# A change to a kernel

A Trainium2 kernel in raw Bass. Each change is traced through the code before it is run; then its result is given, and at the end why.

## The inputs

From the reference program:

~~~python
D_MODEL = 2048
BATCH = 1
SEQ = 256
DEPTH = 2
HEAD_DIM = 128
N_HEADS_A = D_MODEL // HEAD_DIM
N_KV_A = 4
ROT_DIM = HEAD_DIM // 4
IDX_HEADS = 16
IDX_DIM = 64
IDX_ROT = IDX_DIM // 4
TOPK_MAX = 256
N_HEADS_B = D_MODEL // HEAD_DIM
N_KV_B = 4
BLOCK_Q = 128
PLE_DIM = 256
ROPE_THETA = 500000.0
LN_EPS = 1e-5
N_A_LAYERS = DEPTH // 2
N_B_LAYERS = DEPTH - N_A_LAYERS
ALPHA = (2.0 * DEPTH) ** 0.25
BETA = (8.0 * DEPTH) ** -0.25
WIDTH_A = N_HEADS_A * HEAD_DIM
KVW_A = N_KV_A * HEAD_DIM
SPLITS_A = tuple(int(c) for c in np.cumsum([WIDTH_A, KVW_A, KVW_A, WIDTH_A, IDX_HEADS * IDX_DIM, IDX_DIM]))
COLS_A = WIDTH_A + 2 * KVW_A + WIDTH_A + IDX_HEADS * IDX_DIM + IDX_DIM + IDX_HEADS
WIDTH_B = N_HEADS_B * HEAD_DIM
KVW_B = N_KV_B * HEAD_DIM
DEPTH_2 = 1
MIX_WIDTH = D_MODEL
MLA_WIDTH = D_MODEL // 2
HGRN_WIDTH = MIX_WIDTH - MLA_WIDTH
MLA_HEADS = 8
MLA_V_DIM = MLA_WIDTH // MLA_HEADS
MLA_NOPE_DIM = 128
MLA_ROPE_DIM = 64
MLA_Q_RANK = D_MODEL // 4
N_MOD = 6
def setup_inputs(seed=0):
    out = dict(first_inputs(seed))
    for name, value in second_inputs(seed + 1).items():
        if name != "x":
            out[name + "_2"] = value
    return out
def setup_inputs(seed=0):
    import zlib
    import numpy as np
    out = dict(_drawn_inputs(seed))
    spreads = {}
    factors = {'b_mod_2': 3.718,
     'post_mix_g_2': 4.153,
     'pre_mlp_g_2': 4.052,
     'post_mlp_g_2': 4.531,
     'q_norm_g_2': 8.0,
     'kv_norm_g_2': 8.0,
     'hgrn_norm_g_2': 18.612,
     'hgrn_lb_logits_fwd_2': 4.75,
     'hgrn_lb_logits_bwd_2': 4.359}
    for name, (base, spread) in spreads.items():
        noise = np.random.default_rng([zlib.crc32(name.encode()), seed]).standard_normal(out[name].shape)
        drawn = base * np.exp(spread * noise) if base else spread * noise
        out[name] = __import__('jax').numpy.asarray(drawn.astype(out[name].dtype))
    for name, factor in factors.items():
        out[name] = (out[name] * factor).astype(out[name].dtype)
    return out
~~~

## The kernel

This version passes the check below. Parts that the changes do not touch are left out, as marked.

~~~python
from collections import defaultdict, namedtuple
from contextlib import ExitStack
import concourse.bass as bass
from concourse import mybir
F32 = mybir.dt.float32
F32R = mybir.dt.float32r
I32 = mybir.dt.int32
U8 = mybir.dt.uint8
ACT = mybir.ActivationFunctionType
ALU = mybir.AluOpType
AXX = mybir.AxisListType.X
P = 128
RB = 2
T = RB * P
D = 2048
KT = D // P
HD = 128
# ... lines 18 to 30 left out
HH = 8
LEVELS = 8
BH, STEPS = 2, 12
BATCHES = HH // BH
def turned_at(n):
# ... lines 36 to 38 left out
    return b + 1 if n % STEPS == STEPS - 1 and b + 1 < BATCHES else None
# ... lines 40 to 89 left out
    at, slots, counts, before = 0, [], [], []
# ... lines 91 to 101 left out
    return slots, counts, before, sorted((last[k], k) for k in range(4))
# ... lines 103 to 115 left out
    slots, before, last = [], [], [-1] * (RING + len(SPARE_SLOTS))
# ... lines 117 to 137 left out
    lead = LEAD[st.mods[u]]
    if lead[j + 1] > lead[j]:
        return st.t0[u] + lead[j], quarter_at(st, u, j) + 1
    return None
class Lane:
    def __init__(self, eng, step):
        self.eng, self.step = eng, step
        self.base, self.n = {}, defaultdict(int)
    def at(self, key="step"):
        return self.base.get(key, 0) + self.n[key]
    def did(self, ins):
        ins.then_inc(self.step, 1)
        self.n["step"] += 1
    def sync(self):
        self.eng.wait_ge(self.step, self.at())
    def link(self, ins):
        self.did(ins)
        self.sync()
    def loop(self, count, per, body, first=0):
        if count == 1:
            body(first)
            return
        if count <= 0:
            return
        start = {k: self.at(k) for k in set(per) | set(self.n)}
        with self.eng.Fori(0, count) as i:
            self.base = {k: start[k] + i * per[k] if per.get(k) else start[k] for k in start}
            self.n = defaultdict(int)
            body(i + first if first else i)
            got = {k: n for k, n in self.n.items() if n}
            assert got == {k: n for k, n in per.items() if n}, f"a turn counts {got}"
        self.base = {}
        self.n = defaultdict(int, {k: start[k] + count * per.get(k, 0) for k in start})
def heads_three_deep(lane, per, turn, count, unroll):
    def head(i, j):
        return unroll * i + j, j % unroll, i + j // unroll
    def three(i, j):
        return [head(i, j + 2 - back) for back in range(3)]
    turn(head(0, 0), None, None)
    turn(head(0, 1), head(0, 0), None)
    turns = (count - 2) // unroll
    def body(i):
        for j in range(unroll):
            turn(*three(i, j))
    lane.loop(turns, per, body)
    for j in range(unroll * turns, count):
        turn(*[head(0, j + 2 - back) if j + 2 - back < count else None for back in range(3)])
def heads_in_turn(turn, count):
    for i in range(count + 2):
        turn(*[h if 0 <= h < count else None for h in (i, i - 1, i - 2)])
def kind(x, n):
    return x[:, BH * T * n:BH * T * n + BH * T]
# ... lines 190 to 195 stand in the diff
def span_products(m, i):
    return m.h_f[:] if i == 0 else m.h_p[:, 1024 - (2048 >> i):1024 - (1024 >> i)]
def build(nc, d, out):
    ctx = ExitStack()
    with ctx:
        m = memory(nc, ctx, d, out)
        block = ctx.enter_context(nc.Block())
        @block.sync
        def _(eng):
            sync_program(nc, eng, m, d, out)
        @block.gpsimd
        def _(eng):
            pool_program(nc, eng, m, d)
        @block.scalar
        def _(eng):
            scalar_program(nc, eng, m, d)
        @block.vector
        def _(eng):
            vector_program(nc, eng, m, d)
        @block.tensor
        def _(eng):
            tensor_program(nc, eng, m, d)
def memory(nc, ctx, d, out):
    m = Names()
    def sb(name, shape, dt=F32):
        return ctx.enter_context(nc.sbuf_tensor(name, shape, dt))
    def ps(name, shape):
        return ctx.enter_context(nc.psum_tensor(name, shape, F32))
    def sem(name):
        return ctx.enter_context(nc.semaphore(name))
    arena = nc.alloc_sbuf_tensor("arena", [P, WORDS], F32)
    base = nc.lookup_mloc(arena).addr
    def at(name, word, shape, dt=F32):
        n = 1
        for x in shape[1:]:
            n *= x
        assert word + (n // 4 if dt == U8 else n) <= WORDS, (name, word + n)
        return nc.alloc_sbuf_tensor_at(name, shape, dt, offset=base + 4 * word)
    raw_words = 4 * 4 * 512
    raw_arena = nc.alloc_sbuf_tensor("raw", [P, 4, 2048], F32)
    raw_base = nc.lookup_mloc(raw_arena).addr
    m.raw = raw_arena
    def at_raw(name, word, shape, dt=F32):
        n = 1
        for x in shape[1:]:
            n *= x
        assert word + n <= raw_words, (name, word + n)
        return nc.alloc_sbuf_tensor_at(name, shape, dt, offset=raw_base + 4 * word)
    m.hi, m.lo = sb("w_high", [P, RING, 2048], F32R), sb("w_low", [P, RING, 2048], F32R)
    m.xx = sb("x_high_and_low", [P, KT, 2, T], F32R)
    m.xh, m.xl = m.xx[:, :, 0, :], m.xx[:, :, 1, :]
    m.const = sb("const", [P, NCONST])
# ... lines 248 to 284 left out
    m.a_l1 = at("a_logits_1", 18432, [P, NH, 2 * HD])
# ... lines 286 to 296 left out
    m.b_z11 = at("b_scores_11", 15360, [P, NH * HD])
# ... lines 298 to 304 left out
    m.pv = at("proj_hi", 8192, [P, RB, 1024])
    m.h_l0 = at("h_bound_logits", 14336, [P, 2, 2, 1024])
    m.h_t = at("h_one_minus", 20736, [P, RB, 512])
    m.h_w = at("h_decayed", 10240, [P, 4 * BH * T])
    m.h_f = at("h_forget_t", 12288, [P, 2 * BH * T])
    m.h_p = at("h_span_products", 13312, [P, 2 * BH * T])
    m.h_qt = at("h_q_t", 14336, [P, BH * T])
    m.h_ks = at("h_k_sum", 14848, [P, BH * T])
    m.h_at = at("h_weights_t", 15360, [P, 2, 2, BH, RB, P])
    m.h_op = at("h_operands", 17408, [P, 2, 2 * BH * T])
# ... lines 315 to 331 left out
    m.a_pt = [at("a_probs_t_0", 4096 + 6224, [P, 3, GROUP * HD]), at("a_probs_t_1", 16544, [P, 3, GROUP * HD])]
    m.a_og = at("a_out_gated", 1792, [P, 2, RB, GROUP * HD])
    m.b_sp = [at(f"b_softplus_{c}", w, [P, 2, GROUP * HD]) for c, w in enumerate((19712, 21248, 18176, 14336))]
    m.b_sp2 = [at(f"b_softplus_late_{c}", w, [P, GROUP * HD]) for c, w in enumerate((20736, 22272, 19200, 17408))]
    m.b_og = at("b_out_gated", 20736, [P, 2, RB, GROUP * HD])
    m.h_mask = at("h_level_masks", 22784, [P, LEVELS - 1, P], U8)
# ... lines 338 to 346 left out
    m.tu = ps("aside", [P, 4, 512])
# ... lines 348 to 458 left out
    m.s_h_sq = sem("h_squared")
# ... lines 460 to 463 left out
    m.s_h_a0 = sem("h_own_weights")
# ... lines 465 to 467 left out
    m.s_h_k1 = sem("h_keys")
# ... lines 469 to 484 left out
    m.s_h_red = sem("h_level_chosen")
    m.s_h_o = sem("h_o")
    m.s_h_oc = sem("h_oc")
# ... lines 488 to 514 left out
def scores(m, c):
    w = GROUP * HD
    return m.pb[:, :, 1024 + w * c:1024 + w * c + w], m.b_z11[:, w * c:w * c + w]
def logits(m, c):
    w = GROUP * HD
# ... lines 520 to 526 left out
def sync_program(nc, sp, m, d, out):
# ... lines 528 to 538 left out
    def load_unit(name, u, after=()):
# ... lines 540 to 573 left out
    bring(m.h_mask[:], d.level_masks.rearrange("p (a b) -> p a b", a=LEVELS - 1), m.s_h_consts)
# ... lines 575 to 654 left out
def scalar_program(nc, act, m, d):
# ... lines 656 to 747 left out
    def index_aside(b):
# ... lines 749 to 752 left out
        if 0 <= t < IDX_PAIRS:
            if t >= 2:
                act.wait_ge(m.s_a_idx_done, t - 1)
            for hh, bank in enumerate((m.t[:, 1, 0:384], m.u[:, 1, 0:384])):
                act.wait_ge(m.s_a_dots, t + 1)
                act.activation(m.a_rl[:, t % 2, hh], bank, ACT.Relu, scale=IDX_D ** -0.5 * IDX_H ** -0.5).then_inc(m.s_a_relu, 1)
# ... lines 759 to 763 left out
    def exps(c):
        act.wait_ge(m.s_a_nmax, c + 1)
        lg0, lg1 = logits(m, c)
        for hh in range(GROUP):
            for rb, x in enumerate((lg0[:, hh], lg1[:, hh])):
                act.activation(x, x, ACT.Exp, bias=m.a_nm[:, c, rb, hh:hh + 1], accum_out=m.a_sum[:, c, rb, hh:hh + 1]).then_inc(m.s_a_p, 1)
    def a_scores_aside(b):
# ... lines 771 to 774 left out
        if 0 <= t < PAIRS:
            act.wait_ge(m.s_a_z, t + 1)
            for hh, bank in enumerate((m.t[:, 1], m.u[:, 1])):
                h = HD * (2 * t + hh)
                act.activation(m.pa[:, 0, h:h + HD], bank[:, 0:HD], ACT.Copy, scale=HD ** -0.5).then_inc(m.s_a_zc, 1)
                act.activation(m.a_l1[:, 2 * t + hh], bank[:, HD:3 * HD], ACT.Copy, scale=HD ** -0.5).then_inc(m.s_a_zc, 1)
# ... lines 781 to 787 left out
    def head_high(bank, h):
        return act.activation(m.xh[:, bass.ds(h, 1), :].rearrange("p k t -> p (k t)"), m.t[:, bank, T:2 * T], ACT.Copy)
# ... lines 790 to 811 left out
        gemm(name_out, nothing, late=2)
# ... lines 813 to 847 left out
    def scores_aside(b):
# ... lines 849 to 852 left out
        if 0 <= t < PAIRS:
            act.wait_ge(m.s_b_z, t + 1)
            for hh, bank in enumerate((m.t[:, 1], m.u[:, 1])):
                h = HD * (2 * t + hh)
                act.activation(m.pb[:, :, 1024 + h:1024 + h + HD], bank[:, 0:T].rearrange("p (r e) -> p r e", r=RB), ACT.Copy, scale=HD ** -0.5)\
                   .then_inc(m.s_b_zc, 1)
                act.activation(m.b_z11[:, h:h + HD], bank[:, T:384], ACT.Copy, scale=HD ** -0.5).then_inc(m.s_b_zc, 1)
# ... lines 860 to 893 left out
    group_high(0, m.s_b_ogt, m.s_b_xh)
    weights(2)
    weights(3)
    group_high(1, m.s_b_ogt, m.s_b_xh)
    gate = PLAN["b_gate"]
    act.wait_ge(m.s_g_free[1], (gate.s0 + gate.units) // 2 + 1)
    last_gates = m.pb[:, :, 3072 + 1536:3072 + 2048]
    act.activation(last_gates, last_gates, ACT.Silu).then_inc(m.s_b_gate3, 1)
    group_high(2, m.s_b_ogt, m.s_b_xh)
    group_high(3, m.s_b_ogt, m.s_b_xh)
    high_unit("b_out", 0, [3])
    norm_and_embed("b_out", "ple1", 1)
    def last_gate():
        st = PLAN["ple1"]
        act.activation(m.ple_s[:, 1, 1], product(st, 1, 1)[:, 1], ACT.Sigmoid).then_inc(m.s_g_free[1], 1)
    rows_in("c_f", last_gate)
    act.wait_ge(m.s_res_stored, 16)
    def forget(st, i, k):
        keep(m.pf, 0, ACT.Sigmoid)(st, i, k)
        if i == 1:
            act.wait_ge(m.s_h_lb, k + 1)
            act.activation(m.h_l0[:, k, 0], m.h_l0[:, k, 0], ACT.Sigmoid).then_inc(m.s_h_lbs, 1)
    gemm("c_f", forget, late=1)
    high_unit("c_hq", 0, [3])
    gemm("c_hq", keep(m.pq, 0), late=2)
    def heads_slot(n):
        b, step = divmod(n, STEPS)
        t = turned_at(n)
        if t is not None:
            act.wait_ge(m.s_h_tr, t + 1)
            if t:
                act.wait_ge(m.s_h_am, LEVELS * t)
            forget = m.g[:, 2:4].rearrange("p h (d t) -> p d h t", d=2)
            act.activation(m.h_qt[:], m.u[:, 0], ACT.Copy).then_inc(m.s_h_qc, 1)
            act.activation(m.h_f[:].rearrange("p (d h t) -> p d h t", d=2, h=BH), forget, ACT.Copy).then_inc(m.s_h_fc, 1)
            keys = m.h_w[:].rearrange("p (d h t) -> p d h t", d=4, h=BH)[:, 0:4:3]
            act.activation(keys, forget, ACT.Identity, scale=-1.0, bias=1.0).then_inc(m.s_h_k1, 1)
        if step == 3:
            act.wait_ge(m.s_h_dg, b + 1)
            act.activation(m.h_at[:, b % 2, 0].rearrange("p h b t -> p (h b t)"), m.u[:, 1], ACT.Copy).then_inc(m.s_h_a0, 1)
        i = step - 2
        if 0 <= i < LEVELS - 1:
            half, k = 1 << i, (LEVELS - 1) * b + i
            act.wait_ge(m.s_h_mul, LEVELS * b + i + 1)
            if i == 0:
                act.wait_ge(m.s_h_k1, b + 1)
            if k >= 2:
                act.wait_ge(m.s_h_am, products_before(k - 2) + 1)
            for n, (left, right) in enumerate(((0, 3), (1, 2))):
                operand = kind(m.h_op[:, k % 2], n).rearrange("p (s a e) -> p s a e", a=2, e=half)
                act.activation(operand, crossed(m.h_w, left, right, half), ACT.Copy).then_inc(m.s_h_op, 1)
        if step == 10:
# ... lines 946 to 952 stand in the diff
               .then_inc(m.s_h_oc, 1)
            for i in range(BH):
                h = BH * b + i
                for rb in range(RB):
                    act.activation(m.pf[:, rb, HD * h:HD * h + HD], bank[:, T * i + P * rb:T * i + P * rb + P], ACT.Square, accum_out=m.h_ms[:, rb, h:h + 1])\
                       .then_inc(m.s_h_sq, 1)
    def by_rows(name, first, tile, func, col, slots, ahead):
        st, done = PLAN[name], first
        for u in range(st.units):
            for j in range(4):
                if j == 3:
                    if func == ACT.Silu:
                        slots(8 * (done + u) + 6)
                    for rb in range(RB):
                        if rb == 0:
                            act.wait_ge(m.s_r_done, done + u + 1)
                        else:
                            act.wait_ge(m.s_w_used, 4 * (st.g0 + u) + 8)
                        act.activation(tile[:, rb, col + st.width * u:col + st.width * (u + 1)], m.g[:, rb, 0:st.width], func).then_inc(m.s_r_free[rb], 1)
                        if rb == 0 and func != ACT.Silu:
                            slots(8 * (done + u) + 6)
                    slots(8 * (done + u) + 7)
                else:
                    for rb in range(RB):
                        slots(8 * (done + u) + 2 * j + rb)
                ahead(u, j)
    def ahead_of(name):
        st = PLAN[name]
        def ahead(u, j):
            if j == 0:
                high_unit(name, u, [3])
            elif u + 1 < st.units:
                high_unit(name, u + 1, [j - 1])
            elif (name, j) != ("c_hg", 3):
                high_unit(st.next, 0, [j - 1])
        return ahead
    act.wait_ge(m.s_h_consts, 64)
# ... lines 990 to 996 stand in the diff
    def with_norm(n):
        if n == STEPS * BATCHES - 1:
            latent_high(0)
            latent_high(1)
        heads_slot(n)
        if n == MLA_STD_SLOT:
            std(0, 2 * RB)
    by_rows("c_mla", 2, m.pm, ACT.Copy, 0, heads_slot, ahead_of("c_mla"))
    by_rows("c_hg", 4, m.pg, ACT.Silu, 0, with_norm, ahead_of("c_hg"))
    latent_high(2)
    high_unit("uq", 0, [2])
    uq, ukv = PLAN["uq"], PLAN["ukv"]
    def h_std(heads, n):
        act.wait_ge(m.s_h_ms1, n)
        act.activation(m.h_r[:, :, heads], m.h_ms[:, :, heads], ACT.Sqrt).then_inc(m.s_h_std, 1)
    h_std(slice(0, HH - BH), 1)
    h_std(slice(HH - BH, HH), 2)
    act.activation(m.mq[:].rearrange("p r h e -> p (r h) e")[:, :, NOPE + ROPE:], m.ones[:, 0:ROPE].unsqueeze(1).broadcast_to((P, RB * MH, ROPE)),
                   ACT.Copy, scale=0.0).then_inc(m.s_m_pad, 1)
    high_unit("uq", 0, [3])
    for j in range(4):
        act.wait_ge(m.s_w_used, 4 * uq.g0 + 4 + j + 1)
        act.activation(m.mq[:, :, 2 * j:2 * j + 2, 0:NOPE + ROPE],
                       m.g[:, 2 * (j % 2):2 * (j % 2) + 2, 0:384].rearrange("p r (h e) -> p r h e", h=2), ACT.Copy).then_inc(m.s_g_free[j % 2], 1)
        if j == 1:
            head_columns(8, 2)
        if j == 2:
            head_columns(12, 1)
        high(ukv, 0, [j])
    for j in range(4):
        act.wait_ge(m.s_w_used, 4 * ukv.g0 + 4 + j + 1)
        act.activation(m.mkv[:, :, 512 * j:512 * j + 512], m.g[:, 2 * (j % 2):2 * (j % 2) + 2, :], ACT.Copy).then_inc(m.s_g_free[j % 2], 1)
        if j == 0:
            head_columns(14, 1)
            high_unit("c_oh", 0, [0])
        if j >= 2:
            high_unit("c_oh", 0, [j - 1])
    mscale = (NOPE + ROPE) ** -0.5
    def mla_slot(n):
        if n == 0:
            act.wait_ge(m.s_m_krt_t, 1)
            act.activation(m.m_krt[:], m.u[:, 1, 0:T], ACT.Copy).then_inc(m.s_m_krt_c, 1)
            for c, bank in enumerate((m.t[:, 0], m.t[:, 1], m.u[:, 0], m.u[:, 1])):
                act.wait_ge(m.s_m_ktp, c + 1)
                act.activation(m.m_ktt[:, 2 * c:2 * c + 2, :], bank.rearrange("p (h t) -> p h t", h=2), ACT.Copy).then_inc(m.s_m_ktc, 1)
        h, odd = divmod(n - MLA_FIRST_SLOT, 2)
        if 0 <= h < MH and not odd:
            act.wait_ge(m.s_m_qtp, h + 1)
            act.activation(m.m_qt[:].rearrange("p a t -> p (a t)"), m.t[:, 0, :], ACT.Copy).then_inc(m.s_m_qtc, 1)
        if 0 <= h - 1 < MH and not odd:
            act.wait_ge(m.s_m_ptp, h)
            act.activation(m.m_pt[:].rearrange("p a t -> p (a t)"), m.u[:, 0, :], ACT.Copy).then_inc(m.s_m_ptc, 1)
# ... lines 1049 to 1183 left out
def vector_program(nc, dve, m, d):
# ... lines 1185 to 1358 left out
    def index_aside(b):
        t, k = b - DOTS_AT, (b - DOTS_AT) % 2
        if 0 <= t < IDX_PAIRS:
            dve.wait_ge(m.s_a_relu, 2 * t + 2)
            for hh in range(2):
                for rb in range(RB):
                    s = m.a_score[:, blocks[rb]]
                    ins = stt(s, m.a_rl[:, k, hh, blocks[rb]], m.pa[:, rb, 6208 + 2 * t + hh:6209 + 2 * t + hh], s, ALU.mult, ALU.add)
                    if (hh, rb) != (1, 1):
                        lane.did(ins)
                if hh == 0:
# ... lines 1370 to 1384 left out
    for n, (first, heads) in enumerate(((NH, NKV), (0, NH))):
        for rb in range(RB):
            rope(m.pa[:, rb, HD * first:HD * (first + heads)].rearrange("p (h e) -> p h e", e=HD)[:, :, 0:2 * ROT_A], heads, ROT_A, 0, rb, m.a_rope)
# ... lines 1388 to 1401 left out
    def head_low(bank, h):
        xl, xh = (x[:, bass.ds(h, 1), :].rearrange("p k t -> p (k t)") for x in (m.xl, m.xh))
        return dve.tensor_tensor(xl, m.t[:, bank, T:2 * T], xh.bitcast(F32), ALU.subtract)
# ... lines 1405 to 1408 left out
    def a_gated(c):
# ... lines 1410 to 1412 left out
        for hh in range(GROUP):
            h, g = slice(HD * hh, HD * hh + HD), 3072 + HD * (GROUP * c + hh)
            for rb in range(RB):
                ins = stt(m.a_og[:, c % 2, rb, h], m.pairs[c][:, rb, h], m.a_rs[:, c, rb, hh:hh + 1], m.pa[:, rb, g:g + HD], ALU.mult, ALU.mult)
                if (hh, rb) != (GROUP - 1, RB - 1):
# ... lines 1418 to 1522 left out
    def gate_group(c):
# ... lines 1524 to 1526 left out
        g = 3072 + GROUP * HD * c
        dve.tensor_tensor(m.b_og[:, c % 2], m.pairs[c][:, :, :], m.pb[:, :, g:g + GROUP * HD], ALU.mult).then_inc(m.s_b_ogr, 1)
# ... lines 1529 to 1575 left out
    def embedded(rb):
        x, e = m.res[:, rb, chunk(3)], m.ple_s[:, 1, rb]
        if rb == 0:
            dve.wait_ge(m.s_rows2_landed, 32)
            dve.wait_ge(m.s_ple_full, 8)
            dve.wait_ge(m.s_first_gate, 1)
            lane.link(dve.tensor_tensor(e, e, m.u[:, rb], ALU.mult))
            lane.link(dve.tensor_tensor(x, x, e, ALU.add))
        else:
            dve.wait_ge(m.s_g_free[1], PLAN["ple1"].s0 // 2 + 3)
            dve.tensor_tensor(e, e, m.u[:, rb], ALU.mult).then_inc(m.s_ple_free, 1)
            dve.wait_ge(m.s_ple_free, 9)
            dve.tensor_tensor(x, x, e, ALU.add).then_inc(m.s_x4_ready, 1)
            dve.wait_ge(m.s_x4_ready, 4)
        lane.link(dve.bn_stats(m.st[:, rb, 3, :], x))
        lane.link(dve.bn_aggr(m.mv[:, rb, :], m.st[:, rb, 0:4, :]))
        row_mean_square(rb)
        inverse_std(rb, rb + 1)
        row_normed(rb, 0)
    rows_in(row_normed, "c_f", embedded)
    def forget_gates(u):
        dve.wait_ge(m.s_g_free[u % 2], PLAN["c_f"].s0 // 2 + u // 2 + 2)
        dve.wait_ge(m.s_h_lbs, 1 + u // 2)
        f = m.pf[:, :, 512 * u:512 * u + 512]
        bound = m.h_l0[:, u // 2, 0, 512 * (u % 2):512 * (u % 2) + 512].unsqueeze(1).broadcast_to((P, RB, 512))
        lane.link(dve.tensor_scalar(m.h_t[:], f, -1.0, 1.0, ALU.mult, ALU.add))
        lane.link(dve.tensor_tensor(m.h_t[:], m.h_t[:], bound, ALU.mult))
        dve.tensor_tensor(f, f, m.h_t[:], ALU.add).then_inc(m.s_h_fr, 1)
    def forget(st, i, k):
        def bound(dr):
            dve.wait_ge(m.s_h_rows, 32 * (dr + 1))
            b = m.h_l0[:, dr, 0]
            dve.tensor_tensor(b, b, m.h_l0[:, dr, 1], ALU.subtract).then_inc(m.s_h_lb, 1)
        if (i, k) == (0, 1):
            bound(0)
        if (i, k) == (1, 0):
            forget_gates(0)
            bound(1)
        if (i, k) == (1, 1):
            forget_gates(1)
            dve.wait_ge(m.s_h_fr, 2)
            forget_gates(2)
    gemm("c_f", forget, late=1)
    low_unit("c_hq", 0, [3])
    def last_forget(st, i, k):
        if k == 0:
            dve.wait_ge(m.s_h_fr, 3)
            forget_gates(3)
    gemm("c_hq", last_forget, late=2)
    mod_rows(2, MODS_FIRST, MODS_GATE)
    dve.wait_ge(m.s_h_consts, 64)
    def chosen(b, i):
# ... lines 1628 to 1634 stand in the diff
        def by(side):
            return totals[:, :, side:side + 1].broadcast_to((P, totals.shape[1], half))
        suffixes, prefixes = (m.h_w[:, 2 * BH * T * n:2 * BH * T * (n + 1)].rearrange("p (s a e) -> p s a e", a=2, e=half) for n in range(2))
        lane.sync()
        lane.did(dve.tensor_tensor(prefixes[:, :, 1, :], prefixes[:, :, 1, :], by(0), ALU.mult))
        dve.tensor_tensor(suffixes[:, :, 0, :], suffixes[:, :, 0, :], by(1), ALU.mult).then_inc(m.s_h_mul, 1)
        if i < LEVELS - 2:
            lane.did(dve.tensor_tensor(span_products(m, i + 1), totals[:, :, 0], totals[:, :, 1], ALU.mult))
    def heads_slot(n):
        b, step = divmod(n, STEPS)
        if step == int(b == 0):
            dve.wait_ge(m.s_h_qc, b + 1)
            dve.wait_ge(m.s_h_fc, b + 1)
            back, forward = kind(m.h_w, 1), kind(m.h_w, 2)
            lane.did(dve.tensor_tensor(forward, m.h_qt[:], m.h_f[:, 0:BH * T], ALU.mult))
            dve.tensor_tensor(back, m.h_qt[:], m.h_f[:, BH * T:2 * BH * T], ALU.mult).then_inc(m.s_h_mul, 1)
            dve.wait_ge(m.s_h_k1, b + 1)
            dve.tensor_tensor(m.h_ks[:], kind(m.h_w, 0), kind(m.h_w, 3), ALU.add).then_inc(m.s_h_kc, 1)
        i = step - 2
        if 0 <= i < LEVELS - 1:
            dve.wait_ge(m.s_h_op, 2 * (LEVELS - 1) * b + 2 * i + 2)
            if i == 0:
                dve.wait_ge(m.s_h_kc, b + 1)
            spans_doubled(i)
        i = step - 4
        if 0 <= i < LEVELS - 1:
            dve.wait_ge(m.s_h_am, LEVELS * b + i + 1)
            if i == 0:
                dve.wait_ge(m.s_h_a0, b + 1)
            chosen(b, i)
    parts = ((slice(0, QRANK), 0), (slice(QRANK, QRANK + KVRANK), RB))
    def mla_norm(n):
        if n == MLA_STD_SLOT - 1:
            for rb in range(RB):
                dve.wait_ge(m.s_r_free[rb], 4)
            for s, n0 in parts:
                for rb in range(RB):
                    lane.did(dve.bn_stats(m.st[:, rb, n0 // RB, :], m.pm[:, rb, s]))
            lane.sync()
            for s, n0 in parts:
                for rb in range(RB):
                    lane.did(dve.bn_aggr(m.mv[:, n0 + rb, :], m.st[:, rb, n0 // RB:n0 // RB + 1, :]))
            lane.sync()
            lane.link(dve.tensor_tensor(m.msq[:], m.mv[:, :, 0], m.mv[:, :, 0], ALU.mult))
            stt(m.msq[:], m.msq[:], RMS_EPS, m.mv[:, :, 1], ALU.add, ALU.add).then_inc(m.s_var_ready, 1)
        if n == MLA_STD_SLOT + 1:
            inverse_std(0, 2 * RB)
            for s, n0 in parts:
                for rb in range(RB):
                    ins = stt(m.pm[:, rb, s], m.pm[:, rb, s], m.rstd[:, n0 + rb:n0 + rb + 1], m.m_rg[:, s], ALU.mult, ALU.mult)
                    if n0 + rb < 2 * RB - 1:
                        lane.did(ins)
            ins.then_inc(m.s_m_norm, 1)
        if n == MLA_ROPE_SLOT:
            lane.link(dve.memset(m.m_krd[:], 0.0))
            for rb in range(RB):
                rope(m.pm[:, rb:rb + 1, QRANK + KVRANK:], 1, ROT_M, na, rb, m.m_rope, m.m_krd[:, rb:rb + 1, 0:ROPE])
    low_unit("c_hi", 0, [2])
    by_rows = [("c_hi", u, j) for u in range(2) for j in range(4)] + [("c_mla", u, j) for u in range(2) for j in range(4)]
    by_rows += [("c_hg", u, j) for u in range(2) for j in range(4)]
    following = by_rows[3:] + [("uq", 0, j) for j in range(3)]
    for b in range(24):
        heads_slot(2 * b)
        mla_norm(2 * b)
        if b:
            name, u, j = following[b - 1]
            low_unit(name, u, [j])
# ... lines 1702 to 1708 stand in the diff
        dve.tensor_tensor(m.xl[:, k, :], latent_banks[q].rearrange("p (k t) -> p k t", k=2), m.xh[:, k, :].bitcast(F32), ALU.subtract).then_inc(m.s_m_pml, 1)
    latent_low(0)
    latent_low(1)
    latent_low(2)
    low_unit(name, u, [j])
    def h_mean_squares(heads, n):
        dve.wait_ge(m.s_h_sq, RB * n)
        dve.tensor_scalar(m.h_ms[:, :, heads], m.h_ms[:, :, heads], 1.0 / HD, RMS_EPS, ALU.mult, ALU.add).then_inc(m.s_h_ms1, 1)
    def h_inverse_std(heads, n):
        dve.wait_ge(m.s_h_std, n)
        lane.link(dve.reciprocal(m.h_r[:, :, heads], m.h_r[:, :, heads]))
    def h_normed(first, last):
        for h in range(first, last):
            e = slice(HD * h, HD * h + HD)
            for rb in range(RB):
                ins = stt(m.pq[:, rb, e], m.pq[:, rb, e], m.h_r[:, rb, h:h + 1], m.pg[:, rb, e], ALU.mult, ALU.mult)
                if (h, rb) != (last - 1, RB - 1):
                    lane.did(ins)
        ins.then_inc(m.s_y_ready, 1)
        lane.n["y"] += 1
    ukv = PLAN["ukv"]
    h_mean_squares(slice(0, HH - BH), HH - BH)
    h_mean_squares(slice(HH - BH, HH), HH)
    h_inverse_std(slice(0, HH - BH), 1)
    for rb in range(RB):
        dve.wait_ge(m.s_r_free[rb], 6)
    h_normed(0, 2)
    h_normed(2, 4)
    low_unit("uq", 0, [3])
    h_normed(4, 6)
    low(ukv, 0, [0])
    head_columns(8, 2)
    low(ukv, 0, [1])
    head_columns(12, 1)
    h_inverse_std(slice(HH - BH, HH), 2)
    h_normed(6, 8)
    low(ukv, 0, [2])
    products_kept("uq")
    for rb in range(RB):
        rope(m.mq[:, rb, :, NOPE:NOPE + ROPE], MH, ROT_M, na, rb, m.m_rope2)
        if rb == 0:
            low(ukv, 0, [3])
            head_columns(14, 1)
    dve.memset(m.m_nm[:], 0.0).then_inc(m.s_m_ready, 1)
    low_unit("c_oh", 0, [0])
    dve.wait_ge(m.s_m_ready, 1)
    mscale = (NOPE + ROPE) ** -0.5
    def mla_slot(n):
        h, odd = divmod(n - MLA_FIRST_SLOT, 2)
        if 0 <= h < MH and odd:
            dve.wait_ge(m.s_m_s, h + 1)
            lane.link(dve.tensor_reduce(m.m_nm[:, h % 2], m.t[:, 1, :].rearrange("p (r s) -> p r s", r=RB), AXX, ALU.max, negate=True))
# ... lines 1761 to 1977 left out
def tensor_program(nc, pe, m, d):
    lane = Lane(pe, m.s_pe_step)
    def quarter(st, u, j, pair, x0, first, last, xh=m.xh, xl=m.xl, middle=None):
        pe.wait_ge(m.s_raw_used, quarter_at(st, u, j) + 5)
        for kk in range(st.kq):
            if middle and kk == st.kq // 2:
                middle()
            for rb in range(RB):
                a = slice(P * rb, P * rb + P)
                hi, lo = (split_tile(m, which, st, u, j, st.width * kk, st.width * kk + st.width) for which in range(2))
                bank = (m.g[:, 2 * pair + rb] if pair < 2 else m.tu[:, 2 * pair - 4 + rb])[:, 0:st.width]
                for n, (x, w) in enumerate(((xh, hi), (xh, lo), (xl, hi))):
                    ins = pe.matmul(bank, x[:, x0 + kk, a], w,
                                    start=first and kk == 0 and n == 0, stop=last and kk == st.kq - 1 and n == 2)
        ins.then_inc(m.s_w_used, 1)
    def half(st, u, j, bank, rb, x0, first, last, between=None, xh=m.xh, xl=m.xl):
        for kk in range(st.kq):
# ... lines 1995 to 1997 left out
            for n, (x, w) in enumerate(((xh, hi), (xh, lo), (xl, hi))):
                ins = pe.matmul(bank[:, 0:st.width], x[:, x0 + kk, P * rb:P * rb + P], w,
# ... lines 2000 to 2008 left out
        def last(st, u, half_s, pair, aside, xh=m.xh, xl=m.xl):
# ... lines 2010 to 2023 left out
    def gemm(name, after=None, first=None, aside=None, last=None):
# ... lines 2025 to 2129 left out
    def keys(src, col0, banks):
        for kv in range(NKV):
            for rb in range(RB):
                c = T * (kv % 2) + P * rb
                ins = pe.transpose(banks[:, kv // 2, c:c + P], src[:, rb, col0 + HD * kv:col0 + HD * kv + HD], m.ident)
        return ins
    def index_aside(b):
# ... lines 2137 to 2141 left out
        if 0 <= t < IDX_PAIRS:
# ... lines 2143 to 2145 left out
            for hh, bank in enumerate((m.t[:, 1], m.u[:, 1])):
                e = slice(IDX_D * hh, IDX_D * hh + IDX_D)
                pe.matmul(bank[:, 0:P], m.a_iqt[e, t % 2, 0:P], m.a_ikt[e, 0:P], start=True, stop=True)
                ins = pe.matmul(bank[:, P:384], m.a_iqt[e, t % 2, P:T], m.a_ikt[e, :], start=True, stop=True)
# ... lines 2150 to 2156 left out
    def a_scores_aside(b):
        if b == A_KEYS_AT:
            pe.wait_ge(m.s_a_relu, 2 * IDX_PAIRS)
            pe.wait_ge(m.s_a_roped, 1)
            keys(m.pa, 2048, m.t).then_inc(m.s_a_ktp, 1)
        t = b - A_DOTS_AT
        if 0 <= t < PAIRS:
# ... lines 2164 to 2166 left out
            for hh, bank in enumerate((m.t[:, 1], m.u[:, 1])):
                kv, q = (2 * t + hh) // GROUP, m.a_qt[:, t % 2, T * hh:T * hh + T]
                pe.matmul(bank[:, 0:P], q[:, 0:P], m.a_kt[:, kv, 0:P], start=True, stop=True)
                ins = pe.matmul(bank[:, P:384], q[:, P:T], m.a_kt[:, kv, :], start=True, stop=True)
# ... lines 2171 to 2177 left out
    def query_pieces(proj, q0, t, transposed):
        def src(a):
            q = q0 + HD * (2 * t + a // 2)
            return proj[:, a % 2, q:q + HD]
# ... lines 2182 to 2184 left out
    def probs_transposed(c):
        pe.wait_ge(m.s_a_p, 2 * GROUP * (c + 1))
        lg0, lg1 = logits(m, c)
        for n, (lg, first) in enumerate(((lg0, 0), (lg1, 0), (lg1, P))):
# ... lines 2189 to 2193 left out
            pieces(lambda hh: m.g[:, i % 4, P * hh:P * hh + P], lambda hh: lg[:, hh, first:first + P], GROUP, m.s_a_ptp)
    def attend_group(c, probs, v, ready, split, done):
# ... lines 2196 to 2199 left out
        for hh in range(GROUP):
            h = slice(HD * hh, HD * hh + HD)
# ... lines 2202 to 2205 left out
    def group_columns(c, og, gated, transposed):
        pe.wait_ge(gated, c + 1)
        pieces(lambda a: m.pairs[c][:, a // 4, P * (a % 4):P * (a % 4) + P],
               lambda a: og[:, c % 2, a % 2, HD * (a // 2):HD * (a // 2) + HD], 2 * GROUP, transposed)
    def a_attend(c):
        v = [m.pa[:, s, 2560 + HD * c:2560 + HD * c + HD] for s in range(RB)]
# ... lines 2212 to 2258 left out
    def scores_aside(b):
        if b == B_KEYS_AT:
# ... lines 2261 to 2263 left out
            keys(m.pb, 0, m.t).then_inc(m.s_b_k_t, 1)
        t = b - B_DOTS_AT
        if 0 <= t < PAIRS:
# ... lines 2267 to 2269 left out
            for hh, bank in enumerate((m.t[:, 1], m.u[:, 1])):
                kv, q = (2 * t + hh) // GROUP, m.b_qt[:, t % 2, T * hh:T * hh + T]
                pe.matmul(bank[:, 0:T], m.b_kt[:, kv, 0:P], q, start=True, stop=True)
                ins = pe.matmul(bank[:, T:384], m.b_kt[:, kv, P:T], q[:, P:T], start=True, stop=True)
# ... lines 2274 to 2276 left out
            if t == 0:
                pe.wait_ge(m.s_b_k_copied, 1)
            query_pieces(m.pb, 1024, t, m.s_b_qtp)
    gemm("b_gate", aside=scores_aside)
    gate = PLAN["b_gate"]
    def later_sums(c):
        pe.wait_ge(m.s_b_spr, 2 * c + 2)
        first, second = m.b_sp[c], m.b_sp2[c]
        for n, (own, other) in enumerate(((second[:], None), (first[:, 0], None), (first[:, 1], second[:]))):
            i = 3 * c + n
            if i < 4:
                pe.wait_ge(m.s_g_free[i // 2], (gate.s0 + gate.units) // 2 + 1)
            else:
                pe.wait_ge(m.s_b_a1, i - 3)
            bank = m.g[:, i % 4]
            ins = pe.matmul(bank, m.ge, own, start=True, stop=other is None)
            if other is not None:
                ins = pe.matmul(bank, m.ones, other, start=False, stop=True)
            ins.then_inc(m.s_b_sfx, 1)
    def b_attend(c):
        v = [m.pb[:, s, 512 + HD * c:512 + HD * c + HD] for s in range(RB)]
        z01, z2 = scores(m, c)
        attend_group(c, [z01[:, 0], z01[:, 1], z2], v, (m.s_b_ex, 2 * c + 2), m.s_b_done, m.s_b_o)
    def b_columns(c):
        group_columns(c, m.b_og, m.s_b_ogr, m.s_b_ogt)
    later_sums(0)
    later_sums(1)
    b_attend(0)
    later_sums(2)
    b_attend(1)
    b_columns(0)
    later_sums(3)
    b_attend(2)
    b_columns(1)
    b_attend(3)
    b_columns(2)
    between, go = rows_arriving(m.c_h, ROWS_THREE, TURNS_AHEAD_C, (1, 3))
    norm_and_embed("b_out", "ple1", 1, groups_arriving(m.s_b_done, lambda: b_columns(3)), row_by_row(between, 3))
    gemm("c_f", None, go)
    gemm("c_hq")
    pe.wait_ge(m.s_ple_free, 9)
    pe.wait_ge(m.s_raw_used, PLAN["c_hi"].q0[0] + 4)
    mod_turn(MODS_FIRST, MODS_GATE)
    columns_split()
    hq = PLAN["c_hq"]
    pe.wait_ge(m.s_g_free[0], (hq.s0 + hq.units) // 2 + 1)
    def heads_slot(n):
        b, step = divmod(n, STEPS)
        t = turned_at(n)
        if t is not None:
            if t == 0:
                pe.wait_ge(m.s_mod_row, 2)
                pe.wait_ge(m.s_h_fr, 4)
# ... lines 2330 to 2335 stand in the diff
                    pe.transpose(m.u[:, 0, T * i + P * rb:T * i + P * rb + P], m.pq[:, rb, h:h + HD], m.ident)
            for i in range(BH):
                h = HD * (BH * t + i)
                for dr in range(2):
                    for rb in range(RB):
                        c = T * dr + P * rb
                        ins = pe.transpose(m.g[:, 2 + i, c:c + P], m.pf[:, rb, 1024 * dr + h:1024 * dr + h + HD], m.ident)
            ins.then_inc(m.s_h_tr, 1)
        if step == 2:
# ... lines 2345 to 2351 stand in the diff
        i = step - 3
        if 0 <= i < LEVELS:
            k = (LEVELS - 1) * b + i
            if i < LEVELS - 1:
# ... lines 2356 to 2368 stand in the diff
                    if i < LEVELS - 1:
# ... lines 2370 to 2376 stand in the diff
            pe.wait_ge(m.s_h_off, b + 1)
            pe.wait_ge(m.s_r_free[RB - 1], 1 + BH * b // 4)
            for hh in range(BH):
# ... lines 2380 to 2386 stand in the diff
        st = PLAN[name]
        for u in range(st.units):
            for j in range(4):
                pe.wait_ge(m.s_raw_used, quarter_at(st, u, j) + 5)
                for rb in range(RB):
                    if j == 0 and first + u:
                        pe.wait_ge(m.s_r_free[rb], first + u)
                    ins = half(st, u, j, m.g[:, rb], rb, 4 * j, j == 0, j == 3)
                    if rb:
                        ins.then_inc(m.s_w_used, 1)
                    elif j == 3:
                        ins.then_inc(m.s_r_done, 1)
# ... lines 2399 to 2405 stand in the diff
                c = T * q + P * kt
                ins = pe.transpose(latent_banks[q][:, T * kt + P * rb:T * kt + P * rb + P], m.pm[:, rb, c:c + P], m.ident)
        ins.then_inc(m.s_m_pmt, 1)
# ... lines 2409 to 2415 stand in the diff
    by_rows("c_hg", 4, with_latent)
    latent_columns(2)
    for rb in range(RB):
        pe.wait_ge(m.s_r_free[rb], 6)
    pe.wait_ge(m.s_m_pml, 2)
    uq, ukv = PLAN["uq"], PLAN["ukv"]
    h_y = lane.n["y"]
    def head_columns(q):
        pe.wait_ge(m.s_y_ready, h_y + q + 1)
        blocks(bank_for_columns(), lambda kt, rb: m.pq[:, rb, T * q + P * kt:T * q + P * kt + P])
    for st, x0 in ((uq, 0), (ukv, 4)):
        for j in range(4):
            if st is ukv and j == 0:
                pe.wait_ge(m.s_m_pml, 3)
            if st is uq and j == 1:
                pe.wait_ge(m.s_m_pml, 3)
                pe.wait_ge(m.s_h_oc, BATCHES)
                pe.wait_ge(m.s_h_sq, RB * HH)
            pe.wait_ge(m.s_g_free[j % 2], (st.s0 + j) // 2 + 1)
            quarter(st, 0, j, j % 2, x0, True, True)
            if st is uq and j == 1:
                head_columns(0)
                head_columns(1)
            if st is uq and j == 2:
                head_columns(2)
            if st is ukv and j == 0:
                head_columns(3)
    def mla_slot(n):
        if n == 0:
            pe.wait_ge(m.s_m_ready, 1)
            pe.wait_ge(m.s_m_pad, 1)
            for k in range(2):
                pe.wait_ge(m.s_g_free[k], (ukv.s0 + 4) // 2 + 1)
            pe.wait_ge(m.s_h_oc, BATCHES)
            pe.wait_ge(m.s_h_sq, RB * HH)
            pieces(lambda rb: m.u[:, 1, P * rb:P * rb + P], lambda rb: m.m_krd[:, rb], RB, m.s_m_krt_t)
            for c, bank in enumerate((m.t[:, 0], m.t[:, 1], m.u[:, 0], m.u[:, 1])):
                if c == 3:
                    pe.wait_ge(m.s_m_krt_c, 1)
                pieces(lambda a: bank[:, P * a:P * a + P],
                       lambda a: m.mkv[:, a % 2, (NOPE + VD) * (2 * c + a // 2):(NOPE + VD) * (2 * c + a // 2) + NOPE], 4, m.s_m_ktp)
        h, odd = divmod(n - MLA_FIRST_SLOT, 2)
        if 0 <= h < MH and not odd:
            pe.wait_ge(m.s_m_ktc, 4)
            pieces(lambda a: m.t[:, 0, P * a:P * a + P], lambda a: m.mq[:, a % 2, h, P * (a // 2):P * (a // 2) + P], 4, m.s_m_qtp)
        if 0 <= h - 1 < MH and not odd:
            pe.wait_ge(m.s_m_p, 2 * h)
            pieces(lambda a: m.u[:, 0, P * a:P * a + P], lambda a: m.m_lg[:, a // 2, P * (a % 2):P * (a % 2) + P], 4, m.s_m_ptp)
        if 0 <= h - 2 < MH and not odd:
            pe.wait_ge(m.s_m_ogr, h - 1)
            pieces(lambda rb: m.u[:, 1, T + P * rb:T + P * rb + P], lambda rb: m.m_og[:, rb], RB, m.s_m_ogt)
        if 0 <= h < MH and odd:
# ... lines 2468 to 2610 left out
def shape_constants():
# ... lines 2612 to 2618 left out
    masks = [(s // (P >> l) // 2 == t // (P >> l) // 2) & (s // (P >> l) != t // (P >> l)) for l in range(1, LEVELS)]
# ... lines 2620 to 2699 left out
~~~

## The check

Each version is built for the chip and then run in the instruction-level simulator with its race detector on. The run must end, and the outputs must be finite and agree with the reference within bounds. A version can fail by a data race, a semaphore race, a deadlock, NaN or inf, wrong values, a read of memory that it has not written, or a refusal by the build. The simulator fills memory that was never written with NaN and refuses most reads of bytes that still belong to an earlier tile. The race detector takes semaphore waits and drains, with what follows from them, as order. Queue order serves between TensorE's matmuls and transposes, except in the row-tile case below; on another engine it does not order a compute instruction's write after an earlier compute instruction's read, whatever the distance. It also counts as data races, when nothing orders them, two engines on one PSUM bank and 32-partition quadrant, reads included; two matmuls from different row tiles of one tiling mode into one bank and quadrant; and two Pool instructions in which different Q7 cores both read or both write the same 16 partitions, the cores being counted from each operand's start partition. A wait on an engine's compute instruction covers its earlier compute instructions. Most reads of SBUF or PSUM bytes last written under another tensor's name are refused, padding included.

## Change 1, to the kernel above

~~~diff
--- before.py
+++ after.py
@@ -190,6 +190,8 @@
 def crossed(x, left, right, half):
     d = kind(x, left)
     return bass.AP(tensor=d.tensor, offset=d.offset, ap=[d.ap[0], [2 * half, BH * T // (2 * half)], [BH * T * (right - left) + half, 2], [1, half]])
+def level_bank(m, i):
+    return (m.t[:, 0], m.t[:, 1], m.u[:, 0])[i % 3]
 def products_before(k):
     b, i = divmod(k, LEVELS - 1)
     return LEVELS * b + i
@@ -946,7 +948,7 @@
             act.wait_ge(m.s_h_am, LEVELS * (b + 1))
             act.activation(m.h_at[:, b % 2, 1].rearrange("p h b t -> p (h b t)"), m.t[:, 1], ACT.Copy).then_inc(m.s_h_off, 1)
         if step == 11:
-            bank = m.t[:, 0]
+            bank = m.u[:, 1]
             act.wait_ge(m.s_h_o, b + 1)
             heads = slice(HD * BH * b, HD * BH * (b + 1))
             act.activation(m.pq[:, :, heads].rearrange("p r (h e) -> p r h e", h=BH), bank.rearrange("p (h r e) -> p r h e", h=BH, r=RB), ACT.Copy)\
@@ -990,7 +992,7 @@
     high_unit("c_hi", 0, [2])
     by_rows("c_hi", 0, m.pv, ACT.Copy, 0, heads_slot, ahead_of("c_hi"))
     mod_store(2, MODS_FIRST, MODS_GATE)
-    latent_banks = (m.u[:, 0], m.u[:, 1], m.g[:, 3])
+    latent_banks = (m.g[:, 2], m.g[:, 3], m.u[:, 0])
     def latent_high(q):
         act.wait_ge(m.s_m_pmt, q + 1)
         act.activation(m.xh[:, 2 * q:2 * q + 2, :], latent_banks[q].rearrange("p (k t) -> p k t", k=2), ACT.Copy).then_inc(m.s_m_pmh, 1)
@@ -1628,7 +1630,7 @@
         own = m.h_at[:, b % 2, 0].rearrange("p h b t -> p (h b) t")
         mask = m.h_mask[:, LEVELS - 2 - i:LEVELS - 1 - i, :].broadcast_to((P, BH * RB, P))
         dve.wait_ge(m.s_h_red, (LEVELS - 1) * b + i)
-        dve.copy_predicated(own, mask, m.t[:, i % 2].rearrange("p (a t) -> p a t", t=P)).then_inc(m.s_h_red, 1)
+        dve.copy_predicated(own, mask, level_bank(m, i).rearrange("p (a t) -> p a t", t=P)).then_inc(m.s_h_red, 1)
     def spans_doubled(i):
         half = 1 << i
         totals = span_products(m, i).rearrange("p (s a) -> p s a", a=2)
@@ -1702,7 +1704,7 @@
         heads_slot(2 * b + 1)
         mla_norm(2 * b + 1)
     name, u, j = following[23]
-    latent_banks = (m.u[:, 0], m.u[:, 1], m.g[:, 3])
+    latent_banks = (m.g[:, 2], m.g[:, 3], m.u[:, 0])
     def latent_low(q):
         dve.wait_ge(m.s_m_pmh, q + 1)
         k = slice(2 * q, 2 * q + 2)
@@ -2330,6 +2332,7 @@
                 pe.wait_ge(m.s_g_free[1], (hq.s0 + hq.units) // 2 + 1)
             else:
                 pe.wait_ge(m.s_h_k1, t)
+                pe.wait_ge(m.s_h_red, (LEVELS - 1) * t - 1)
             for i in range(BH):
                 h = HD * (BH * t + i)
                 for rb in range(RB):
@@ -2345,7 +2348,8 @@
             pe.wait_ge(m.s_h_kc, b + 1)
             pe.wait_ge(m.s_h_qc, b + 1)
             if b:
-                pe.wait_ge(m.s_h_a0, b)
+                pe.wait_ge(m.s_h_oc, b)
+                pe.wait_ge(m.s_h_sq, RB * BH * b)
             for c in range(0, BH * T, P):
                 ins = pe.matmul(m.u[:, 1, c:c + P], m.h_ks[:, c:c + P], m.h_qt[:, c:c + P], start=True, stop=True)
             ins.then_inc(m.s_h_dg, 1)
@@ -2356,13 +2360,10 @@
                 pe.wait_ge(m.s_h_op, 2 * k + 2)
             else:
                 pe.wait_ge(m.s_h_mul, LEVELS * b + LEVELS)
-            if i == 0 and b:
-                pe.wait_ge(m.s_h_oc, b)
-                pe.wait_ge(m.s_h_sq, RB * BH * b)
             if i == 1:
                 pe.wait_ge(m.s_h_off, b)
-            if i >= 2:
-                pe.wait_ge(m.s_h_red, k - 1)
+            if i >= 3:
+                pe.wait_ge(m.s_h_red, k - 2)
             for hh in range(BH):
                 for blk in range(RB):
                     own, other = T * hh + P * blk, T * hh + P * (1 - blk)
@@ -2370,7 +2371,7 @@
                         keys, queries = m.h_op[:, k % 2, own:own + P], m.h_op[:, k % 2, BH * T + own:BH * T + own + P]
                     else:
                         keys, queries = kind(m.h_w, 3 * blk)[:, own:own + P], kind(m.h_w, 2 - blk)[:, other:other + P]
-                    ins = pe.matmul(m.t[:, i % 2, own:own + P], keys, queries, start=True, stop=True)
+                    ins = pe.matmul(level_bank(m, i)[:, own:own + P], keys, queries, start=True, stop=True)
             ins.then_inc(m.s_h_am, 1)
         if step == 11:
             pe.wait_ge(m.s_h_red, (LEVELS - 1) * (b + 1))
@@ -2380,7 +2381,7 @@
                 h = HD * (BH * b + hh)
                 for blk in range(RB):
                     for k in range(RB):
-                        ins = pe.matmul(m.t[:, 0, T * hh + P * blk:T * hh + P * blk + P], m.h_at[:, b % 2, int(k != blk), hh, k, :], m.pv[:, k, h:h + HD],
+                        ins = pe.matmul(m.u[:, 1, T * hh + P * blk:T * hh + P * blk + P], m.h_at[:, b % 2, int(k != blk), hh, k, :], m.pv[:, k, h:h + HD],
                                         start=k == 0, stop=k == 1)
             ins.then_inc(m.s_h_o, 1)
     def by_rows(name, first, slots):
@@ -2399,7 +2400,7 @@
                     slots(8 * (first + u) + 2 * j + rb)
     by_rows("c_hi", 0, heads_slot)
     by_rows("c_mla", 2, heads_slot)
-    latent_banks = (m.u[:, 0], m.u[:, 1], m.g[:, 3])
+    latent_banks = (m.g[:, 2], m.g[:, 3], m.u[:, 0])
     def latent_columns(q):
         for kt in range(2):
             for rb in range(RB):
@@ -2409,7 +2410,7 @@
     def with_latent(n):
         if n == STEPS * BATCHES - 1:
             pe.wait_ge(m.s_m_norm, 1)
-            pe.wait_ge(m.s_h_a0, BATCHES)
+            pe.wait_ge(m.s_h_k1, BATCHES)
             latent_columns(0)
             latent_columns(1)
         heads_slot(n)
~~~

### Trace

1. Hunks in order.
 - New `level_bank(m, i)`: `t[0]`, `t[1]`, `u[0]` by `i % 3`.
 - Scalar step 11 reads the head outputs from `m.u[:, 1]`, formerly `m.t[:, 0]`.
 - Scalar `latent_banks` becomes `g[2], g[3], u[0]`, formerly `u[0], u[1], g[3]`.
 - Vector `chosen` reads `level_bank(m, i)`.
 - Vector `latent_banks` changes likewise.
 - Tensor turn, for t > 0, gains a wait on `s_h_red` for 7t-1.
 - Tensor step 2 waits on `s_h_oc` and `s_h_sq` instead of `s_h_a0`.
 - Tensor level loop: the `i == 0` waits go, and `i >= 2` with k-1 becomes `i >= 3` with k-2.
 - Level matmuls write `level_bank`; output matmuls write `u[1]`.
 - Tensor `latent_banks` changes; the wait before it moves from `s_h_a0` to `s_h_k1`.

2. Who owns each bank in a batch. Levels 0 to 7 go to t0, t1, u0, t0, t1, u0, t0, t1. Scalar step 10 reads `m.t[:, 1]` for the last level, and 7 % 3 = 1, so the reader and the writer agree. `chosen` runs for i = 0..6 with the same function. The other uses are `u[0]` for the turned queries, and `u[1]` for the diagonal products and then the outputs.

3. Is a level written over a bank still being read? `chosen(b, i)` raises `s_h_red` to 7b+i+1. Level i reuses the bank of level i-3, whose read gives 7b+i-2 = k-2, the new value. For b = 0: i = 3 waits for 1, i = 5 waits for 3 (level 2 read), i = 7 waits for 5 (level 4 read). For b = 3, i = 7: k = 28, wait 26, and chosen 4 gives 21+5 = 26. Every reuse within a batch closes exactly.

4. First three levels of a later batch. Level 0 on t0: its last reader is chosen 6 of the previous batch, value 7b, and PE step 11 there waited on `(LEVELS - 1) * (b + 1)`, the same number. The output no longer lies in t0, so the removed `s_h_oc` and `s_h_sq` waits are not needed at this point. Level 1 on t1 retains `pe.wait_ge(m.s_h_off, b)`, covering Scalar's step-10 copy. Level 2 on u0 follows step 2, where `pe.wait_ge(m.s_h_qc, b + 1)` covers Scalar's copy of the turned queries out of u0. In batch 0, t0 and t1 are entered as before, and u0 is first written by the turn, as before.

5. Can the next turn overwrite level 5 in u0? The turn for t = 1 comes at slot 11, ahead of the step-11 wait on `s_h_red`. Level 5 of batch 0 is written at slot 8 and read by DVE at slot 9. The added wait asks for 7-1 = 6, and chosen 5 of batch 0 makes 0+5+1 = 6. For t = 3: 20, against 14+6 = 20. The suspicion ends on that new line. Level 2's read is earlier on the same semaphore.

6. u[1] in sequence. The step-2 diagonal matmuls write it, and Scalar step 3 reads it and raises `s_h_a0`. At step 11 PE writes the outputs into it: is Scalar's read ordered? PE waits for `s_h_red` 7(b+1), and chosen 0 on DVE waited on `s_h_a0` b+1, so the order follows transitively. Then Scalar copies and squares u[1]: one `s_h_oc` per batch and BH*RB = 4 `s_h_sq`. The next diagonal, at step 2 of batch b, waits for `s_h_oc` b and `s_h_sq` 4b: 1 and 4 for b = 1, 3 and 12 for b = 3. All the reads of the previous batch are covered.

7. Do the moved waits close a cycle? PE slot 14 needs Scalar to finish slot 11, which needs `s_h_o` from PE slot 11. Slots 26 and 38 need Scalar slots 23 and 35. Scalar slot 23 is at j = 3 of unit 2, whose `s_w_used` comes from PE's half before PE slot 23. Slot 35 lies at j = 1 of unit 4, ahead of that unit's j = 3 rows. The new turn wait needs DVE slot 9, which needs PE slot 8 and Scalar's operands of slot 8 and earlier; none depend on `s_h_tr` of slot 11. PE also already waited in slot 11 for the later value 7. DVE's `low_unit` before slot 9 prepares `following[3]`, one quarter beyond the one PE has consumed by slot 11. The ring guards are left out and unchanged. No cycle shows.

8. Latent banks. At PE slot 47, `latent_columns(0)` and `(1)` write g2 and g3. Their last readers are Scalar's forget and key copies of the turn for t = 3 in slot 35; the key copy is last and brings `s_h_k1` to 4 = BATCHES, the value awaited. The `by_rows` halves write only `m.g[:, rb]`, that is g0 and g1. `latent_columns(2)` writes u0 after the loop: its last reader is chosen 5 of batch 3, and PE slot 47 waited for `s_h_red` 28. `turned_at(47)` gives None because b + 1 = 4.

9. Who overwrites the latents next? Scalar and DVE read g2 and g3 under matching tuples. `uq` j = 0 uses g0, g1; j = 1 uses g2, g3 and follows `pe.wait_ge(m.s_m_pml, 2)` and the wait for 3. The DVE subtraction follows `s_m_pmh`, so both readers have finished. u0 has its third latent read by `s_m_pml` 3, and `head_columns(0)` comes only after the j = 1 quarter. The definition of `bank_for_columns` is left out, but before it PE has waited for `s_m_pml` 3, `s_h_oc` 4, `s_h_sq` 16, `s_h_red` 28 and `s_h_off` 4, which frees t0, t1, u0 and u1.

10. Bank collisions. The Trainium skill's PSUM page makes two engines in one bank and quadrant an error, reads included. During the latents, DVE may read g2 while Scalar reads g3 and PE writes u0: three banks. During levels, Scalar reads u[1] at step 3 while PE writes t0: separate. Scalar's step-10 read of t1 follows `s_h_am` 8(b+1), and chosen 6 reads t0 then. No pair shares a bank unordered.

11. Legality and accumulation. `m.u[:, 0]` is a 512-column fp32 bank, already read whole, so `copy_predicated` receives the same shape with one PSUM input and an SBUF mask. In u[1], each 128-column output group runs `start=k == 0` then k = 1 consecutively; the skill's PSUM page says `first_mm` clears the whole bank's bits but not data, and no other group interleaves, so sums remain right. Semaphores `s_h_red`, `s_h_k1`, `s_h_oc` and `s_h_sq` each keep a single incrementing engine in order.

12. Weighing. The riskiest new access is the turn's transpose into u0 behind level 5's read, and `pe.wait_ge(m.s_h_red, (LEVELS - 1) * t - 1)` closes it. The shared u[1] is closed at step 2 and step 11. What remains is the unseen column-bank choice and ring guards, both unchanged. The forecast is a pass.

Verdict before the run: it passes the check (chance of passing: 90 in 100).

### Result

The version passed the check.

## Why change 1 passed

A near version failed with a data race:

~~~text
PsumBankConflict: PSUM bank conflict (core 0): PE WRITE(aside) and the earlier DVE READ(aside) both use PSUM bank 6, partitions 0-31, and nothing orders them: the earlier instruction is DVE instruction #809 and engine PE is only synchronized with DVE instructions through #807.
Prior Instruction I-4809 : DVE CopyPredicated wait:S[h_level_chosen]>=26 out=[dt.float32@h_weights_t_110_set+1024:[[2048, 128], [1, 512]]] in=[dt.uint8@h_level_masks_141_set+128:[[896, 128], [0, 4], [1, 128]], dt.float32@aside_set+1024:[[2048, 128], [1, 512]]]  update:S[h_level_chosen]++1
[cut]
~~~

From that version to this one:

~~~diff
--- before.py
+++ after.py
@@ -993,5 +993,5 @@
     by_rows("c_hi", 0, m.pv, ACT.Copy, 0, heads_slot, ahead_of("c_hi"))
     mod_store(2, MODS_FIRST, MODS_GATE)
-    latent_banks = (m.u[:, 0], m.u[:, 1], m.g[:, 3])
+    latent_banks = (m.g[:, 2], m.g[:, 3], m.u[:, 0])
     def latent_high(q):
         act.wait_ge(m.s_m_pmt, q + 1)
@@ -1705,5 +1705,5 @@
         mla_norm(2 * b + 1)
     name, u, j = following[23]
-    latent_banks = (m.u[:, 0], m.u[:, 1], m.g[:, 3])
+    latent_banks = (m.g[:, 2], m.g[:, 3], m.u[:, 0])
     def latent_low(q):
         dve.wait_ge(m.s_m_pmh, q + 1)
@@ -2401,5 +2401,5 @@
     by_rows("c_hi", 0, heads_slot)
     by_rows("c_mla", 2, heads_slot)
-    latent_banks = (m.u[:, 0], m.u[:, 1], m.g[:, 3])
+    latent_banks = (m.g[:, 2], m.g[:, 3], m.u[:, 0])
     def latent_columns(q):
         for kt in range(2):
@@ -2411,5 +2411,5 @@
         if n == STEPS * BATCHES - 1:
             pe.wait_ge(m.s_m_norm, 1)
-            pe.wait_ge(m.s_h_a0, BATCHES)
+            pe.wait_ge(m.s_h_k1, BATCHES)
             latent_columns(0)
             latent_columns(1)
~~~

The easiest place to break is Tensor's slot 47. There `latent_columns(0)` and `latent_columns(1)` write before `heads_slot(47)`, so before that slot's step-11 wait `pe.wait_ge(m.s_h_red, (LEVELS - 1) * (b + 1))`, which asks for 28. Since `level_bank` puts level 5 in `m.u[:, 0]`, `chosen(3, 5)` reads that bank and raises the count to 27. Until slot 47 Tensor has waited only for 26, at level 7 in slot 46.

The near version had `latent_banks = (m.u[:, 0], m.u[:, 1], m.g[:, 3])`, so its first latent write lands in `m.u[:, 0]` on that weaker order. Its message names the read: I-4809 waits for `h_level_chosen` at 26, which is b = 3, i = 5, and reads the `aside` tensor at element 1024. The PE write it names is likely `latent_columns(0)`.

Here the first two latents go to `m.g[:, 2]` and `m.g[:, 3]`. Their last Scalar readers belong to the t = 3 turn, ending in the copy that brings `s_h_k1` to 4, and `pe.wait_ge(m.s_h_k1, BATCHES)` awaits it. The third goes to `m.u[:, 0]` after the loop, behind the wait for 28. The PSUM page states the deciding rule: two engines, reads included, may not use one bank and quadrant at once. The message applies it.

On a chip. No chip run of this version is shown, and a pass in the simulator leaves that open.

The trace in hindsight. The forecast was right. Step 8 decided it: the early latents take banks that `s_h_k1` at 4 frees, and the third comes after `s_h_red` 28. That is exactly the order the near version lacked. Steps 3 to 6 close the level banks, the turn and the shared `m.u[:, 1]`; their counts, such as 20 for t = 3 and 3 and 12 for b = 3, recount correctly. Step 12 named the turn as the riskiest access, whereas the near run shows the latent write was the one that broke. Step 7 leaned on left-out ring guards and step 9 on the left-out `bank_for_columns`; the pass settles both doubts for the simulator.

To carry over. When PSUM banks are rotated among more users, list the last reader of each bank and check that every later write, including one placed just before a slot's own waits, follows a wait reaching that reader's count.
